# A change to a kernel

A Trainium2 kernel in Tile. Each change is traced through the code before it is run; then its result is given, and at the end why.

## The inputs

From the reference program:

~~~python
D_MODEL = 1024
BATCH = 1
SEQ = 1024
DEPTH = 1
MIX_WIDTH = D_MODEL
PLE_DIM = 256
DA_WIDTH = MIX_WIDTH // 2
DA_HEADS = 4
DA_V_DIM = DA_WIDTH // DA_HEADS
DA_HEAD_DIM = DA_V_DIM // 2
ROT_DIM = DA_HEAD_DIM // 4
ROPE_THETA = 500000.0
Q_BLOCK = 128
HG_WIDTH = MIX_WIDTH - DA_WIDTH
HG_HEADS = 4
HG_KEY_DIM = HG_WIDTH // HG_HEADS
HG_VAL_DIM = HG_WIDTH // HG_HEADS
CHUNK = 64
D_FF = 2816
CONV_WIDTH = 3
EPS = 1e-6
IN_SPLIT_SIZES = (
    DA_HEADS * 2 * DA_HEAD_DIM,
    DA_HEADS * 2 * DA_HEAD_DIM,
    DA_HEADS * DA_V_DIM,
    HG_HEADS * HG_KEY_DIM,
    HG_HEADS * HG_KEY_DIM,
    HG_HEADS * HG_KEY_DIM,
    HG_HEADS * HG_VAL_DIM,
    HG_HEADS * HG_VAL_DIM,
)
IN_COLS = sum(IN_SPLIT_SIZES)
IN_SPLIT_POINTS = tuple(int(c) for c in np.cumsum(IN_SPLIT_SIZES)[:-1])
HEAD_DIM = 64
CONV_HEADS = 4
ATTN_HEADS = 8
SGU_HEADS = 4
CONV_W = CONV_HEADS * HEAD_DIM
ATTN_W = ATTN_HEADS * HEAD_DIM
SGU_W = SGU_HEADS * HEAD_DIM
D_MIX = CONV_W + ATTN_W + SGU_W
def setup_inputs(seed=0):
    out = dict(first_inputs(seed))
    for name, value in second_inputs(seed + 1).items():
        if name != "x":
            out[name + "_2"] = value
    return out
def setup_inputs(seed=0):
    import zlib
    import numpy as np
    out = dict(_drawn_inputs(seed))
    spreads = {}
    factors = {'lam_q1': 64.0,
     'hg_lb_gamma': 3.104,
     'ffn_conv_b': 5.149,
     'norm_ple_g': 6.537,
     'q_norm_g_2': 5.144,
     'k_norm_g_2': 7.132,
     'sgu_norm_g_2': 6.376,
     'sgu_b_2': 4.696,
     'norm3_g_2': 36.358}
    for name, (base, spread) in spreads.items():
        noise = np.random.default_rng([zlib.crc32(name.encode()), seed]).standard_normal(out[name].shape)
        drawn = base * np.exp(spread * noise) if base else spread * noise
        out[name] = jnp.asarray(drawn.astype(out[name].dtype))
    for name, factor in factors.items():
        out[name] = (out[name] * factor).astype(out[name].dtype)
    return out
~~~

## The kernel

This version passes the check below. Parts that the changes do not touch are left out, as marked.

~~~python
from contextlib import ExitStack
import numpy as np
import concourse.bass as bass
from concourse import mybir
F32 = mybir.dt.float32
F32R = mybir.dt.float32r
I32 = mybir.dt.int32
U8 = mybir.dt.uint8
AF = mybir.ActivationFunctionType
ALU = mybir.AluOpType
AX = mybir.AxisListType
PSUM = bass.MemoryType.PSUM
# ... lines 13 to 15 left out
D = 1024
KD = 8
# ... lines 18 to 24 left out
LAT = dict(stack=0, da_head=0, da_t=724, da_step=3405, da_end=0, hg_load=2324, hg_q=2358, hg_gate=12790,
# ... lines 26 to 30 left out
A_BASE = dict(q=0, k=4, v=8, hq=12, hm=16, hn=20, vh=24, hg=28)
A_ORDER = [(k[:-1], int(k[-1])) for k in (
    "q0 k0 hq0 v0 q1 k1 hg0 v2 q3 q2 hq1 hg1 k2 vh0 hn0 k3 "
    "vh2 hm0 hm1 hg2 hq3 hm2 hq2 hn1 hn2 hm3 hg3 hn3").split()]
B_BASE = dict(b=0, c=2, h=4, q=6, k=10, s=14, u=18, w=20)
B_ORDER = [(k[:-1], int(k[-1])) for k in (
    "q0 k0 u0 s2 q1 w0 u1 s0 b1 h0 k1 b0 c0 k2 c1 q2 "
    "h1 k3 q3").split()]
COLS = {}
# ... lines 40 to 48 left out
def weight_order():
# ... lines 50 to 64 left out
    parts = []
    for n in FF_PARTS:
        parts.append(list(range(k, k + n)))
# ... lines 68 to 70 left out
    for j, n in enumerate(FF_PARTS):
# ... lines 72 to 75 left out
    for j in range(len(parts)):
        upto = parts[j][-1] + 1
        if j + 1 < len(parts):
            upto += 1
        while emitted < upto:
# ... lines 81 to 122 left out
class Kern:
    def __init__(self, tc, aps, dbg=None, upto=None):
# ... lines 125 to 134 left out
        self.halt = next(i for i, e in enumerate(self.seq) if e[0] == "w_ff2")
# ... lines 136 to 144 left out
    def U(self, name, dt=F32):
        return self.upool.tile([P, S], dt, tag="u", name=name)
    def col(self, name, i=0):
        o, _ = COLS[name]
        return self.cols[:, o + i:o + i + 1]
    def _w_dma(self, pool=None):
        mat, b, _ = self.seq[self.ndma]
# ... lines 152 to 155 left out
    def _w_slots(self):
        out, c = [], 0
        for i, (_, _, n) in enumerate(self.seq):
# ... lines 159 to 163 left out
    def _w_split(self, using):
# ... lines 165 to 168 left out
        raw = self.raws.pop(i)
        nc.scalar.activation(out=self.WH[:, s], in_=raw, func=AF.Copy)
        eng = nc.vector if i % 8 == 7 or i < 3 or self.fast else nc.gpsimd
        eng.tensor_tensor(out=self.WL[:, s], in0=raw, in1=self.WH[:, s].bitcast(F32), op=ALU.subtract)
        self.nsplit += 1
        return True
    def w_use(self, mat, b, n=1, ahead=2):
# ... lines 176 to 179 left out
        while ahead and self.ndma <= min(self.nsplit + 1, last):
            self._w_dma()
        for j in range(i, min(i + n + ahead, last + 1)):
            if j < i + n:
                using.add(self.ring[j])
            elif j == i + n + BRK and not (n == 1 and self.seq[j - 1][2] == 2):
                break
            if self.nsplit == j:
                while self.ndma <= j:
# ... lines 189 to 193 left out
    def run_hooks(self, now=False):
        if self.hooks and (now or not self.ordered):
            self.hooks.pop(0)()
            self.log("h")
    def strip(self, s, off, KT, xH, xL, evac, alloc=None, wide=None):
        nc = self.nc
        both = wide() if wide else None
        for h in range(2):
            hs = slice(h * 512, (h + 1) * 512)
            ps = both[:, hs] if wide else (alloc or self.ps_d)()
# ... lines 204 to 217 left out
            if not wide:
                evac(h, ps)
            elif h:
                evac(0, both[:, 0:512])
                evac(1, ps)
            yield 1300
    def token_pair(self, s, xH, xL, evac):
        nc = self.nc
        for t in range(8):
            ps = self.ps_d()[:, 0:256]
            ts = slice(t * P, (t + 1) * P)
            i = 0
            for k in range(KD):
# ... lines 231 to 241 left out
            evac(t, ps)
            yield 24 * 109
    def ps_d(self):
# ... lines 245 to 250 left out
    def merge_in(self, order, *chains):
        chains = dict(zip("012", map(iter, chains)))
        def piece(c):
# ... lines 254 to 257 left out
            r = next(chains[c], None) if c in chains else WAIT
# ... lines 259 to 266 left out
        while chains:
# ... lines 268 to 270 left out
    def merge(self, dense, *aux):
# ... lines 272 to 275 left out
        while more or live:
            ran = False
            for e in live:
                if e[0] <= now:
                    r = next(e[1], None)
                    if r != WAIT:
                        self.log("12"[list(aux).index(e[1])])
                    if r is None:
                        live.remove(e)
                    elif r == WAIT:
# ... lines 286 to 293 left out
            r = next(dense, None) if more and hold <= now else WAIT
# ... lines 295 to 298 left out
            elif isinstance(r, tuple):
                hold = now + r[1]
            elif r != WAIT:
# ... lines 302 to 306 left out
    W_CLASS = dict(P1="11", P2="21", P3="22", P4="T4", P5="T1", P6="T2", P7="T3")
    def wino_begin(self, units, lead):
# ... lines 309 to 315 left out
        for i, (u, k) in enumerate(order):
# ... lines 317 to 321 left out
        self.wq = dict(units=units, order=order, sts=[{} for _ in units], n=0, slot=lambda i: (first + i) % 8, loads=loads, lead=lead)
    def wino_ready(self, upto):
        q = self.wq
        def load(upto):
            while q["loads"] and q["loads"][0][0] <= upto:
                _, u, key = q["loads"].pop(0)
                mat, b = q["units"][u]
                t = self.U("raw_b") if key == "b" else self.rawpool.tile([P, 1024], F32, tag="raw", name="raw_a")
                self.nc.sync.dma_start(out=t, in_=self.aps[mat][b + (key == "b")])
                q["sts"][u][key] = t
                t = None
# ... lines 333 to 361 stand in the diff
        elif k == "P4":
            src = b[:, hi]
        else:
            src = st["s3"][:, hi]
        WH, WL = (w.rearrange("p r (h c) -> p (r h) c", h=2)[:, slot] for w in (self.WH, self.WL))
        nc.scalar.activation(out=WH, in_=src, func=AF.Copy)
        eng = nc.gpsimd if k in ("P1", "P2") and not self.fast else nc.vector
        eng.tensor_tensor(out=WL, in0=src, in1=WH.bitcast(F32), op=ALU.subtract)
        if k == "P5":
            st["s"] = st["a"] = None
        elif k == "P4":
# ... lines 373 to 379 stand in the diff
        n = len(order)
        WH, WL = (w.rearrange("p r (h c) -> p (r h) c", h=2) for w in (self.WH, self.WL))
        ps = {}
        last = len(q["units"]) - 1
        for i, (u, k) in enumerate(order):
            self.wino_ready(i)
            slot = q["slot"](i)
            own = {"P1": "a", "P6": "a", "P7": "a", "P4": "a", "P2": "b", "P5": "d", "P3": "d"}[k]
            fresh = k in ("P1", "P2", "P5")
            if fresh:
                ps[u, own] = banks[own]()
            bank = ps[u, own]
            cls = X[self.W_CLASS[k]]
            for j in range(4):
                wh, wl = WH[:, slot, j * P:(j + 1) * P], WL[:, slot, j * P:(j + 1) * P]
                h, l = cls[j][:, 0:512], cls[j][:, 512:1024]
                for e, (x, y) in enumerate(((wh, h), (wl, h), (wh, l))):
                    nc.tensor.matmul(bank, x, y, start=(fresh and j == 0 and e == 0), stop=(j == 3 and e == 2), skip_group_check=True)
            cls = h = l = None
            if u == last:
                X.pop(self.W_CLASS[k])
            evac(u, k, bank)
            if k in ("P2", "P4", "P3"):
# ... lines 403 to 411 stand in the diff
    def rstd_a(self, a, y, u):
        nc = self.nc
        nc.scalar.activation(out=y, in_=a, func=AF.Ln)
        nc.scalar.activation(out=y, in_=y, func=AF.Exp, scale=-0.5)
        nc.scalar.activation(out=u, in_=y, func=AF.Square, scale=0.5 ** 0.5)
    def rstd_b(self, a, y, u):
        nc = self.nc
        nc.vector.scalar_tensor_tensor(out=u, in0=u, scalar=-1.0, in1=a, op0=ALU.mult, op1=ALU.mult)
        nc.vector.scalar_tensor_tensor(out=y, in0=u, scalar=1.5, in1=y, op0=ALU.add, op1=ALU.mult)
    def set_ln(self):
        if self.aset != "ln":
# ... lines 423 to 428 left out
    def sum_steps(self, sq, width, out, ones, gap, apply=None):
        nc = self.nc
        halves = [slice(h * 512, (h + 1) * 512) for h in range(2)]
        self.set_ln()
        ps = self.ps_n()
        for hs in halves:
            nc.tensor.matmul(ps[:, hs], ones, sq[:, hs], start=True, stop=True)
        a, y, u = sq, out, self.U("rs_u")
        for hs in halves:
            nc.vector.tensor_scalar(out=a[:, hs], in0=ps[:, hs], scalar1=1.0 / width, scalar2=EPS, op0=ALU.mult, op1=ALU.add)
            self.rstd_a(a[:, hs], y[:, hs], u[:, hs])
        yield 1716, gap
        for hs in halves:
            self.rstd_b(a[:, hs], y[:, hs], u[:, hs])
            if apply is not None:
                apply(hs)
    def head_norm(self, x, width, ones, apply):
# ... lines 446 to 448 left out
        R = self.U("hn_R")
        yield from self.sum_steps(sq, width, R, ones, LAT["n_r"], lambda hs: apply(R, hs))
        yield 0, 0
    def hook_steps(self, steps):
        def go():
            if next(steps, None) is not None:
                self.hooks.append(go)
        self.hooks.append(go)
    def norm_tile(self, st, m, xm, gname):
        late = self.norm_parts(st, m, xm, gname)
        if "late" in st:
            st.pop("late")()
        st["late"] = late
        self.norm_square(st, m, xm)
        if m == KD - 1:
            st.pop("late")()
    def norm_parts(self, st, m, xm, gname):
        nc = self.nc
        g = self.col(gname, m)
        H = self.U(f"xH{m}", F32R)
        L = self.U(f"xL{m}", F32R)
        nc.scalar.activation(out=H, in_=xm, func=AF.Copy, scale=g)
        st["H"].append(H)
# ... lines 472 to 478 stand in the diff
            nc.scalar.activation(out=st["acc"], in_=xm, func=AF.Square)
        else:
            sq = self.U("sq")
# ... lines 482 to 488 stand in the diff
        nc = self.nc
        lo, hi = slice(0, 512), slice(512, 1024)
        X, late = st["X"], st["late"]
        i = m // 2
        nc.sync.dma_start(out=spill, in_=xm)
        t = self.U("xg")
        nc.scalar.activation(out=t, in_=xm, func=AF.Copy, scale=self.col(gname, m))
        def high(cls, src):
            c = self.U("x" + cls, F32R)
            nc.scalar.activation(out=c[:, lo], in_=src, func=AF.Copy)
            X.setdefault(cls, []).append(c)
# ... lines 500 to 515 stand in the diff
            st["even"] = t
            return
        w = dict(e=st.pop("even"), t=t)
        def t2():
# ... lines 520 to 548 stand in the diff
        nc.scalar.activation(out=H, in_=x, func=AF.Copy)
        (eng or nc.vector).tensor_tensor(out=L, in0=x, in1=H.bitcast(F32), op=ALU.subtract)
        return H, L
    def build(self):
        tc, nc = self.tc, self.nc
        with ExitStack() as ctx:
            pool = lambda name, bufs, **kw: ctx.enter_context(tc.tile_pool(name=name, bufs=bufs, **kw))
            cst = pool("cst", 1)
            self.rawpool = pool("raw", 2)
            ring = pool("ring", 1)
            self.upool = pool("u", 41)
            self.spool = pool("s", 1)
# ... lines 561 to 585 left out
    def consts(self):
# ... lines 587 to 597 left out
        nc.vector.tensor_reduce(out=sm, in_=pr, axis=AX.X, op=ALU.add)
# ... lines 599 to 601 left out
        nc.vector.tensor_tensor(out=self.nlam, in0=sm[:, 1:2], in1=sm[:, 0:1], op=ALU.subtract)
# ... lines 603 to 605 left out
        o, _ = COLS["gamma"]
# ... lines 607 to 610 left out
        for l in range(2):
            nc.vector.tensor_tensor(out=e[:, :, l], in0=gm[:, :, l], in1=mx, op=ALU.subtract)
# ... lines 613 to 651 left out
    def scale_tables(self):
        nc = self.nc
        nc.gpsimd.tensor_tensor(out=self.SR, in0=self.SR, in1=self.R, op=ALU.mult)
        nc.gpsimd.tensor_tensor(out=self.CR, in0=self.CR, in1=self.R, op=ALU.mult)
    def r_columns(self):
        nc = self.nc
        ps = self.ps_n()
        for t in range(8):
            ts = slice(t * P, (t + 1) * P)
            nc.tensor.transpose(ps[:, ts], self.R[:, ts], self.ident)
        nc.vector.tensor_copy(out=self.Rc, in_=ps.rearrange("p (t c) -> p t c", t=8)[:, :, 0])
        self.done.add("Rc")
    def block1_mix(self):
# ... lines 665 to 668 left out
        with tc.tile_pool(name="psA", bufs=1, space=PSUM) as psA:
            self.ps_o = self.ps_t = lambda: psA.tile([P, 512], F32, tag="t", name="ps_t", bufs=2)
            self.ps_s = self.ps_n = lambda: psA.tile([P, 1024], F32, tag="s", name="ps_s", bufs=2)
            self.ones = self.cst.tile([P, P], F32, name="ones")
            nc.vector.memset(self.ones, 1.0)
            self.one_col = self.ones[:, 0:1]
            self.Rc = self.cst.tile([P, 8], F32, name="Rc")
            ps = self.ps_t()[:, 0:P]
            for i in range(16):
                nc.tensor.matmul(ps, self.ones, self.ones, start=True, stop=True)
            ps = None
            self.set_ln()
            st = dict(H=[], L=[])
            xt = []
            for m in range(KD):
# ... lines 684 to 693 left out
            self.st = dict(H=[], L=[])
# ... lines 695 to 700 left out
    def dense_mix(self, st, xt):
        nc = self.nc
        for m in range(KD):
# ... lines 704 to 706 left out
            if m > 1:
                self.norm_square(st, m - 2, xt[m - 2], nc.vector)
        for m in range(KD - 2, KD):
            self.norm_square(st, m, xt[m], nc.vector)
# ... lines 711 to 716 left out
    def dense_in(self, st):
        nc = self.nc
        xH, xL = st.pop("H"), st.pop("L")
# ... lines 720 to 724 left out
        def rope(key):
            raw = self.raw_qk[key]
            while not rots:
                yield 0, 0
            rot = rots.pop(0)
# ... lines 730 to 737 left out
            self.done.add(key)
        def qk_evac(key):
            raw = self.raw_qk[key] = self.U("raw_" + key)
            def evac(h, ps):
                nc.scalar.copy(out=raw[:, h * 512:(h + 1) * 512], in_=ps)
                if h:
                    self.hook_steps(rope(key))
            return evac
        def qk(c, key):
            return self.strip(self.w_use("w_in", c), 0, KD, xH, xL, qk_evac(key))
        def first(cs, keys):
            ss = self.first_slots
            wide = self.ps_s()
            ps = [[wide[:, 0:512], wide[:, 512:1024]], [self.ps_d(), self.ps_d()]]
            for k in range(KD):
                for s_, p in zip(ss, ps):
                    wh, wl = self.WH[:, s_, k * P:(k + 1) * P], self.WL[:, s_, k * P:(k + 1) * P]
                    for h in range(2):
                        hs = slice(h * 512, (h + 1) * 512)
                        for i, (a, b) in enumerate(((wh, xH[k]), (wl, xH[k]), (wh, xL[k]))):
                            nc.tensor.matmul(p[h], a, b[:, hs], start=(k == 0 and i == 0), stop=(k == KD - 1 and i == 2))
            mine, self.hooks = self.hooks, [self.r_columns, self.rope_tables, self.scale_tables, self.consts]
            for key, p in reversed(list(zip(keys, ps))):
                ev = qk_evac(key)
# ... lines 762 to 769 left out
        def v_da(j):
            def evac(t, ps):
                nc.scalar.activation(out=self.vda[t][:, j * 256:(j + 1) * 256], in_=ps, func=AF.Copy, scale=self.Rc[:, t:t + 1])
            while "Rc" not in self.done:
                yield WAIT
            yield from self.token_pair(self.w_use("w_in", 8 + 2 * j, 2), xH, xL, evac)
# ... lines 776 to 778 left out
        def v_hg(j):
            dst = []
            def evac(t, ps):
# ... lines 782 to 786 left out
            while "Rc" not in self.done:
                yield WAIT
            yield from self.token_pair(self.w_use("w_in", 24 + 2 * j, 2), xH, xL, evac)
        def hg(c, i):
            box = []
            def evac(h, ps):
# ... lines 793 to 795 left out
                nc.vector.tensor_tensor(out=box[0][:, hs], in0=ps, in1=self.R[:, hs], op=ALU.mult)
                if h:
                    nc.sync.dma_start(out=self.scr_hg[i], in_=box[0])
            return self.strip(self.w_use("w_in", c), 0, KD, xH, xL, evac)
# ... lines 800 to 802 left out
        for n, (kind, i) in enumerate(A_ORDER[2:]):
# ... lines 804 to 812 left out
            if kind == "vh":
                yield from v_hg(i // 2)
                key, full = "hv", 2
            else:
                yield from hg(c, 4 * i + ("hq", "hm", "hn", "hg").index(kind))
                key, full = f"hg{i}", 4
            count[key] = count.get(key, 0) + 1
            if count[key] == full:
                self.done.add(key)
    def stack(self, src, scale, roles, out):
        nc = self.nc
        lo = self.U("stk_lo", F32R) if roles == "stationary" else None
        for m in range(2):
            a, b = slice(64 * m, 64 * m + 64), slice(64 - 64 * m, 128 - 64 * m)
            H = self.U(f"stk{m}", F32R)
            nc.scalar.activation(out=H[a], in_=src[a], func=AF.Copy, scale=scale)
            L = lo if lo is not None else self.U(f"stkl{m}", F32R)
            nc.vector.scalar_tensor_tensor(
                out=L[a], in0=src[a], scalar=scale, in1=H[a].bitcast(F32), op0=ALU.mult, op1=ALU.subtract)
            nc.gpsimd.dma_start(out=H[b], in_=L[a] if lo is not None else H[a])
            if lo is not None:
# ... lines 834 to 838 left out
    def diff_attention(self):
# ... lines 840 to 842 left out
        def finish(h, o_raw):
            def apply(R, hs):
                nc.vector.scalar_tensor_tensor(out=o_raw[:, hs], in0=o_raw[:, hs], scalar=self.g08, in1=R[:, hs], op0=ALU.mult, op1=ALU.mult)
# ... lines 846 to 848 left out
            return self.head_norm(o_raw, P, self.ones, apply)
# ... lines 850 to 869 left out
        def back(n):
            while len(pend) > n:
                pd = pend.pop(0)
# ... lines 873 to 880 left out
        for h in range(4):
            while not {f"q{h}", f"k{h}", "consts"} <= self.done:
                yield WAIT
            A, B = [], []
            yield from self.stack(self.raw_qk.pop(f"q{h}"), 0.125, "stationary", A)
            yield from back(1)
            yield from self.stack(self.raw_qk.pop(f"k{h}"), 1.0, "moving", B)
# ... lines 888 to 891 left out
            for i in range(8):
                while "vda" not in self.done:
                    yield WAIT
                pd = pend.pop(0) if len(pend) == 2 else None
# ... lines 896 to 902 left out
                for m in range(2):
                    sc = self.ps_s()
                    for hf in range(2):
                        hs = slice(hf * 512, (hf + 1) * 512)
                        nc.tensor.matmul(sc[:, hs], A[m][:, qs], B[m][0][:, hs], start=True, stop=False)
                        nc.tensor.matmul(sc[:, hs], A[m][:, qs], B[m][1][:, hs], start=False, stop=True)
                    nc.vector.tensor_reduce(out=nm[:, m:m + 1], in_=sc, axis=AX.X, op=ALU.max, negate=True)
# ... lines 910 to 926 left out
                if ended is not None:
                    if i > 0 and next(ended, None) is None:
# ... lines 929 to 931 left out
        A = B = None
# ... lines 933 to 939 left out
    def hgrn(self):
        nc = self.nc
        while "da_s" not in self.done or "hv" not in self.done:
# ... lines 943 to 955 left out
        def gather(K, Q, m):
            out = []
            for X, left, right in ((K, "N", "M"), (Q, "M", "N")):
                x = self.U("gather")
                xv = x.rearrange("p (b two m) -> p b two m", two=2, m=m)
                for side, d in enumerate((left, right)):
                    v = X[d].rearrange("p (b two m) -> p b two m", two=2, m=m)[:, :, side]
# ... lines 963 to 965 left out
        def fin(h, o_raw, sg):
            parts = []
            def apply(R, hs):
                nc.vector.tensor_tensor(out=o_raw[:, hs], in0=o_raw[:, hs], in1=R[:, hs], op=ALU.mult)
                if h > 1:
                    if not parts:
                        parts.extend((self.U(f"oh{h}H", F32R), self.U(f"oh{h}L", F32R)))
                    H, L = parts
                    nc.scalar.activation(out=H[:, hs], in_=o_raw[:, hs], func=AF.Copy)
                    nc.vector.tensor_tensor(out=L[:, hs], in0=o_raw[:, hs], in1=H[:, hs].bitcast(F32), op=ALU.subtract)
                if hs.start:
                    self.dbg(f"o_hg{h}", [o_raw])
                    self.oT[4 + h] = tuple(parts) or o_raw
                    self.done.add(f"ohg{h}")
            steps = self.head_norm(o_raw, P, self.ones, apply)
            yield next(steps)
# ... lines 982 to 998 left out
        tail = loaded = ahead = None
        for h in range(4):
# ... lines 1001 to 1038 left out
            for li, m in enumerate(LEVELS):
# ... lines 1040 to 1052 left out
                if tail is not None and li > 0 and next(tail, None) is None:
                    tail = None
# ... lines 1055 to 1109 left out
            tail = fin(h, o_raw, sg)
# ... lines 1111 to 1113 left out
    def add_x(self, m):
        def evac(h, ps):
# ... lines 1116 to 1118 left out
    def dense_out(self):
        nc = self.nc
        self.x = []
        def load_x():
            m = len(self.x)
            if m < KD:
                self.x.append(self.U(f"xr{m}"))
                nc.sync.dma_start(out=self.x[m], in_=self.aps["xT"][m])
        while "da" not in self.done:
            yield WAIT
        for h in range(4):
            t = self.U("oda")
            nc.sync.dma_start(out=t, in_=self.scr_oda[h])
            self.oT[h] = self.split(t, f"od{h}", eng=nc.gpsimd if h % 2 else nc.vector)
        t = None
        load_x()
        load_x()
        yield 0, LAT["out"]
        blk = 0
        for j, ks in enumerate(([0, 1, 2, 3], [4, 5], [6, 7])):
            if j:
                while f"ohg{2 * j - 1}" not in self.done:
                    yield WAIT
                split = False
                for k in ks:
                    if not isinstance(self.oT[k], tuple):
                        self.oT[k] = self.split(self.oT[k], f"oh{k}", eng=nc.gpsimd if k % 2 else nc.vector)
                        split = True
                if j < 2 and split:
                    yield 0, LAT["out_hg"]
            n = len(ks)
            for b in range(n):
                s = self.w_use("w_out", blk)
                blk += 1
                for i in range(8 // n):
                    m = 8 // n * b + i
                    yield from self.strip(s, i * n * P, n, [self.oT[k][0] for k in ks], [self.oT[k][1] for k in ks], self.add_x(m))
                    load_x()
                    if j == 2:
                        self.norm_tile(self.st, m, self.x[m], "ffn_g")
            for k in ks:
                self.oT.pop(k)
    def ffn1(self):
        tc, nc = self.tc, self.nc
        with tc.tile_pool(name="psF", bufs=1, space=PSUM) as psF:
            self.ps_n = lambda: psF.tile([P, 1024], F32, tag="n", name="ps_n")
            al = lambda: psF.tile([P, 512], F32, tag="f", name="ps_f", bufs=4)
            self.merge(self.dense_ffn1(al))
        self.dbg("x_ffn", self.x)
    def dense_ffn1(self, al):
# ... lines 1169 to 1171 left out
        def gate_up(m):
            a = self.U("a")
            ge = self.U("ge")
            def evac_a(h, ps):
                nc.vector.tensor_tensor(out=a[:, h * 512:(h + 1) * 512], in0=ps, in1=self.R[:, h * 512:(h + 1) * 512], op=ALU.mult)
                if h:
# ... lines 1178 to 1182 left out
                    nc.gpsimd.tensor_tensor(out=ge, in0=ge, in1=self.R, op=ALU.mult)
            def evac_u(h, ps):
                hs = slice(h * 512, (h + 1) * 512)
                nc.vector.tensor_tensor(out=ge[:, hs], in0=ps, in1=ge[:, hs], op=ALU.mult)
                if h:
                    f[m] = self.split(ge, f"f{m}")
            yield from self.strip(self.w_use("w_gate", m), 0, KD, xH, xL, evac_a, al)
            yield from self.strip(self.w_use("w_up", m), 0, KD, xH, xL, evac_u, al)
        nst = dict(H=[], L=[])
        emitted, k0, blk = 0, 0, 0
        for j, n in enumerate(FF_PARTS):
            last = j == len(FF_PARTS) - 1
            upto = k0 + n + (0 if last else 1)
            while emitted < upto:
# ... lines 1197 to 1204 left out
            for b in range(n):
                s = self.w_use("w_down", blk)
                blk += 1
                for i in range(per):
                    m = b * per + i
                    yield from self.strip(s, i * n * P, n, hs, ls, self.add_x(m))
                    if last:
                        self.norm_tile(nst, m, self.x[m], "ple_g")
            for k in range(k0, k0 + n):
                f.pop(k)
            k0 += n
        self.st = nst
    def load_p(self, name):
        ps = []
        for k in range(2):
            t = self.U("pT")
            self.nc.sync.dma_start(out=t, in_=self.aps[name][k])
            ps.append(self.split(t, f"p{k}", eng=self.nc.gpsimd))
        return [a for a, _ in ps], [b for _, b in ps]
    def gate_strip(self, mat, m, al):
        nc = self.nc
        gt = self.U(f"gate{m}")
        def evac(h, ps):
            hs = slice(h * 512, (h + 1) * 512)
            nc.vector.tensor_tensor(out=gt[:, hs], in0=ps, in1=self.R[:, hs], op=ALU.mult)
            if h:
                self.act(AF.Sigmoid, out=gt, in_=gt)
        return gt, self.strip(self.w_use(mat, m), 0, KD, self.st["H"], self.st["L"], evac, al)
    def ple_strip(self, s, off, m, gt, pH, pL, after, alloc=None, wide=None, halves=False):
        nc = self.nc
        def evac(h, ps):
# ... lines 1236 to 1240 left out
            elif h:
                nc.vector.tensor_tensor(out=self.x[m], in0=self.x[m], in1=gt, op=ALU.add)
                after(m)
        return self.strip(s, off, 2, pH, pL, evac, alloc, wide)
    def ple1_mix2(self):
        tc, nc = self.tc, self.nc
        self.scr_x = self.dram.tile([KD + 1, P, 1024], F32, name="scr_x")
        self.scr_y = self.dram.tile([7, P, 1024], F32, name="scr_y")
        self.scr_f = self.dram.tile([NFF2 + KD, P, 1024], F32, name="scr_f")
# ... lines 1250 to 1262 left out
    def dense_ple1(self):
        nc = self.nc
        pH, pL = self.load_p("pT")
        self.acc = [self.U("acc0"), self.U("acc1")]
        self.more_ps = self.ps_t
        xH, xL = [], []
        first = [[self.ps_d, self.ps_d], [self.ps_t, self.ps_t]]
        late = []
        def after(m):
# ... lines 1272 to 1275 left out
            else:
                split(m)
                while late:
                    late.pop()()
                late.append(squares(m, x))
        def squares(m, x):
            sqs = []
            for j in range(2):
                sc = self.col("fin_g", m) if j else 1.0
                sqs.append(self.U("sq") if m else self.acc[j])
                nc.scalar.activation(out=sqs[j], in_=x, func=AF.Square, scale=sc)
            def add():
                for j in range(2 if m else 0):
                    eng = nc.gpsimd if m in (4, 5, 6) or (j and m < KD - 1) else nc.vector
                    eng.tensor_tensor(out=self.acc[j], in0=self.acc[j], in1=sqs[j], op=ALU.add)
            return add
        def split(m):
            g = self.fg1[:, m:m + 1]
            H, L = self.U(f"xH{m}", F32R), self.U(f"xL{m}", F32R)
            nc.scalar.activation(out=H, in_=self.x[m], func=AF.Copy, scale=g)
            nc.vector.scalar_tensor_tensor(out=L, in0=self.x[m], scalar=g, in1=H.bitcast(F32), op0=ALU.mult, op1=ALU.subtract)
            xH.append(H)
            xL.append(L)
            self.x[m] = None
        def ahead(k):
            for s_, p in zip(ss, first):
                wh, wl = self.WH[:, s_, k * P:(k + 1) * P], self.WL[:, s_, k * P:(k + 1) * P]
                for h in range(2):
# ... lines 1304 to 1306 left out
                    for i, (a, b) in enumerate(((wh, xH[k]), (wl, xH[k]), (wh, xL[k]))):
                        nc.tensor.matmul(p[h], a, b[:, hs], start=(k == 0 and i == 0), stop=(k == KD - 1 and i == 2))
        def early():
            split(0)
            split(1)
            while self.ndma <= self.nsplit:
# ... lines 1313 to 1316 left out
        for b in range(2):
            for m in range(5 * b, 5 + 3 * b):
                gt, g = self.gate_strip("w_pgate", m, None)
                if m == KD - 1:
# ... lines 1321 to 1325 left out
            if b:
                self.st = None
                self.more_ps = None
                assert all(k not in "sw" for k, _ in B_ORDER[:2])
# ... lines 1330 to 1332 left out
                split(2)
                split(3)
            for j in range(4):
                yield from self.ple_strip(s, j * 256, 4 * b + j, gts.pop(0), pH, pL, after, wide=self.ps_s)
                if b:
                    ahead(j)
        late.pop()()
        for k in range(4, KD):
# ... lines 1341 to 1347 left out
    def norm_R2(self):
        nc = self.nc
        self.R = self.U("R2")
# ... lines 1351 to 1355 left out
        a0, a1 = self.acc
        self.acc = None
        for hs in halves:
            nc.tensor.matmul(ps[:, hs], self.ones, a1[:, hs], start=True, stop=False)
            nc.tensor.matmul(ps[:, hs], eps, a0[:, hs], start=False, stop=True)
        y, u = self.R, self.U("rs_u")
        for hs in halves:
            nc.vector.tensor_scalar(out=a1[:, hs], in0=ps[:, hs], scalar1=1.0 / D, scalar2=EPS * EPS, op0=ALU.mult, op1=ALU.add)
# ... lines 1364 to 1366 left out
        def first_only():
            R1 = self.U("R1")
            yield from self.sum_steps(a0, D, R1, self.ones, 0)
            nc.sync.dma_start(out=self.scr_x[KD], in_=R1)
# ... lines 1371 to 1373 left out
    def dense_in2(self):
# ... lines 1375 to 1387 left out
        def scaled(key, after):
            t = self.U("p_" + key)
            def evac(h, ps):
                hs = slice(h * 512, (h + 1) * 512)
                nc.vector.tensor_tensor(out=t[:, hs], in0=ps, in1=self.R[:, hs], op=ALU.mult)
                if h:
                    after(t)
            return evac
# ... lines 1396 to 1404 left out
        def c_v():
            cv.extend(self.U(f"cv{i}") for i in range(2))
            def evac(t, ps):
# ... lines 1408 to 1410 left out
            while "Rc" not in self.done:
                yield WAIT
            yield from self.token_pair(self.w_use("w_in2", 20, 2), xH, xL, evac)
            self.hooks.append(cv_norm)
        vsb = []
        def v_sb(j):
# ... lines 1417 to 1419 left out
            def evac(t, ps):
# ... lines 1421 to 1424 left out
            while "Rc" not in self.done:
                yield WAIT
            yield from self.token_pair(self.w_use("w_in2", 14 + 2 * j, 2), xH, xL, evac)
            self.done.add(f"vsb{j}")
        def cv_norm():
            cs = self.U("cvs")
            ss, y, t = (cs[:, 32 * i:32 * (i + 1)].rearrange("p (t g) -> p t g", t=8) for i in range(3))
            for i in range(2):
                sq = self.U("sq")
                nc.gpsimd.tensor_tensor(out=sq, in0=cv[i], in1=cv[i], op=ALU.mult)
                nc.vector.tensor_reduce(out=ss[:, 4 * i:4 * i + 4], in_=sq.rearrange("p (t g e) -> p t g e", t=4, g=4), axis=AX.X, op=ALU.add)
# ... lines 1436 to 1449 left out
        def sgu_try():
            for j in sorted(cu):
# ... lines 1452 to 1464 left out
        def sgu(j):
# ... lines 1466 to 1473 left out
            nc.gpsimd.tensor_tensor(out=y, in0=y, in1=cu.pop(j), op=ALU.mult)
# ... lines 1475 to 1477 left out
        def head_qk(key, gname):
            def after(t):
                def apply(R, hs):
                    nc.vector.scalar_tensor_tensor(out=t[:, hs], in0=t[:, hs], scalar=self.col(gname), in1=R[:, hs], op0=ALU.mult, op1=ALU.mult)
                    if hs.start:
                        self.raw_qk[key] = t
                        self.done.add(key)
                self.hook_steps(self.head_norm(t, 64, self.bd, apply))
            return scaled(key, after)
# ... lines 1487 to 1493 left out
        def conv(j):
            ac, ah, ab = (cin.pop((k, j)) for k in "chb")
# ... lines 1496 to 1518 left out
        for kind, i in B_ORDER[2:]:
            if kind == "w":
                yield from c_v()
            elif kind == "s":
                yield from v_sb(i // 2)
            else:
                yield from self.strip(self.w_use("w_in2", B_BASE[kind] + i), 0, KD, xH, xL, evac_of(kind, i), wide=wide)
# ... lines 1526 to 1529 left out
    def dense_out2(self):
        nc = self.nc
        y = {}
        for j in range(4):
            while f"y{j}" not in self.done:
# ... lines 1535 to 1537 left out
            y[j] = self.split(t, f"y{j}", eng=nc.gpsimd if j % 2 else nc.vector)
        while "R1" not in self.done:
            yield WAIT
        R1 = self.U("R1")
        nc.sync.dma_start(out=R1, in_=self.scr_x[KD])
        self.x = []
        def load_x():
            m = len(self.x)
            if m < KD:
                self.x.append(self.U(f"xr{m}"))
                nc.sync.dma_start(out=self.x[m], in_=self.scr_x[m])
                nc.vector.scalar_tensor_tensor(out=self.x[m], in0=self.x[m], scalar=self.col("fin_g", m), in1=R1, op0=ALU.mult, op1=ALU.mult)
        load_x()
        load_x()
        yield 0, LAT["out2"]
        for b in range(4):
            s = self.w_use("w_out2", b)
            for j in range(2):
                yield from self.strip(s, j * 512, 4, [y[k][0] for k in range(4)], [y[k][1] for k in range(4)], self.add_x(2 * b + j))
                load_x()
        R1 = None
        y.clear()
        nst = dict(X={}, late=[])
        for part in range(2):
            ks = [2 * part, 2 * part + 1]
            for k in ks[:2 - part]:
                while f"yb{k}" not in self.done:
                    yield WAIT
                t = self.U("yld")
                nc.sync.dma_start(out=t, in_=self.scr_y[4 + k])
                self.yT[k] = self.split(t, f"yb{k}", eng=nc.gpsimd)
            while f"yb{2 * part + 1}" not in self.done:
                yield WAIT
            if part:
                self.vsb = t = None
            for b in range(2):
                s = self.w_use("w_out2", 4 + 2 * part + b)
# ... lines 1575 to 1577 left out
                for j in range(4):
                    m = 4 * b + j
                    yield from self.strip(s, j * 256, 2, [self.yT[k][0] for k in ks], [self.yT[k][1] for k in ks], self.add_x(m))
                    if part == 1:
                        self.wino_tile(nst, m, self.x[m], "n2_g", self.scr_f[NFF2 + m])
# ... lines 1583 to 1585 left out
            for k in ks:
                self.yT.pop(k)
        self.st = nst
    def stick_breaking(self):
# ... lines 1590 to 1606 left out
        def product():
# ... lines 1608 to 1616 left out
            if i == 7:
                self.dbg(f"y_b{p}", [yb])
                if p == 3:
                    self.yT[p] = self.split(yb, f"yb{p}")
# ... lines 1621 to 1624 left out
        def drain(left):
            while len(queue) > left or len(turned) > 1:
                if len(turned) > 1:
                    yield product(), 0
                else:
                    u = queue.pop(0)
# ... lines 1631 to 1633 left out
        for p in range(4):
            while f"q{p}" not in self.done or f"k{p}" not in self.done:
                yield WAIT
            A, B = [], []
            yield from self.stack(self.raw_qk.pop(f"q{p}"), 0.125, "stationary", A)
            yield from drain(2)
            yield from self.stack(self.raw_qk.pop(f"k{p}"), 1.0, "moving", B)
            yield from drain(0)
            yield 0, LAT["sb_head"]
            while "vsb0" not in self.done or "vsb1" not in self.done:
                yield WAIT
            yb = self.U("yb")
            for i in range(8):
                n = 8 - i
                w = n * P
                for a in range(2):
                    pd = queue.pop(0) if len(queue) > SB_LAG else None
# ... lines 1651 to 1653 left out
                    for c0 in range(0, w, 512):
                        cn = min(512, w - c0)
                        for part in range(2):
                            nc.tensor.matmul(z[:, c0:c0 + cn], A[a][:, i * P:(i + 1) * P], B[a][part][:, i * P + c0:i * P + c0 + cn],
# ... lines 1658 to 1665 left out
                    queue.append(dict(p=p, i=i, n=n, W=beta, y=yb))
# ... lines 1667 to 1672 left out
                    yield 0, LAT["sb"] + LAT["sb_w"] * w / 1024
        A = B = None
        yield 0, LAT["sb"]
        yield from drain(0)
    def ffn2(self):
        tc, nc = self.tc, self.nc
        with tc.tile_pool(name="psH", bufs=1, space=PSUM) as psH:
            self.ps_n = lambda: psH.tile([P, 1024], F32, tag="n", name="ps_n")
            al = lambda: psH.tile([P, 512], F32, tag="f", name="ps_f", bufs=4)
            self.ff1(al)
            self.merge(self.dense_ff2())
        self.dbg("x_ffn2", self.x)
# ... lines 1685 to 1692 stand in the diff
        self.x = []
        def evac(u, k, ps):
            R = lambda hs: self.R[:, hs]
            e = live.setdefault(u, {})
            if k == "P1":
                e["y0"] = self.U("fr")
                nc.scalar.copy(out=e["y0"][:, lo], in_=ps)
            elif k == "P2":
                nc.vector.tensor_tensor(out=e["y0"][:, lo], in0=ps, in1=e["y0"][:, lo], op=ALU.add)
            elif k == "P6":
                e["u"] = self.U("u23")
                nc.scalar.copy(out=e["u"][:, lo], in_=ps)
            elif k == "P5":
                e["d"] = ps
            elif k == "P7":
                nc.scalar.copy(out=e["u"][:, hi], in_=ps)
                e["y1"] = self.U("fr")
                nc.vector.tensor_tensor(out=e["y1"][:, hi], in0=e.pop("d"), in1=e["u"][:, hi], op=ALU.add)
            elif k == "P4":
                nc.vector.scalar_tensor_tensor(out=e["y1"][:, lo], in0=ps, scalar=0.0, in1=R(lo), op0=ALU.max, op1=ALU.mult)
                nc.vector.scalar_tensor_tensor(out=e["y1"][:, hi], in0=e["y1"][:, hi], scalar=0.0, in1=R(hi), op0=ALU.max, op1=ALU.mult)
                done(2 * u + 1, e.pop("y1"))
            else:
                nc.vector.tensor_tensor(out=e["y0"][:, hi], in0=ps, in1=e.pop("u")[:, lo], op=ALU.add)
                nc.vector.scalar_tensor_tensor(out=e["y0"], in0=e["y0"], scalar=0.0, in1=self.R, op0=ALU.max, op1=ALU.mult)
                done(2 * u, e.pop("y0"))
        def done(m, y):
# ... lines 1720 to 1743 stand in the diff
            self.x.append(self.U(f"xr{m}"))
# ... lines 1745 to 1757 stand in the diff
            for b in range(4):
                s = self.w_use("w_ff2", 4 * j + b)
                self.ff_load(4 * j + 4 + b)
                for i in range(2):
                    m = 2 * b + i
                    self.load_x()
                    yield from self.strip(s, i * 512, 4, [f[k][0] for k in ks], [f[k][1] for k in ks], self.add_x(m))
                    if last:
                        self.norm_tile(nst, m, self.x[m], "n3_g")
                if b and not last:
                    parts(4 * j + 3 + b)
            if not last:
                parts(4 * j + 7)
            for k in ks:
                f.pop(k)
        self.st = nst
    def ple2(self):
        tc, nc = self.tc, self.nc
        with tc.tile_pool(name="psI", bufs=1, space=PSUM) as psI:
            self.ps_n = lambda: psI.tile([P, 1024], F32, tag="n", name="ps_n")
            al = lambda: psI.tile([P, 512], F32, tag="f", name="ps_f", bufs=4)
            self.merge(self.dense_ple2(al))
    def dense_ple2(self, al):
# ... lines 1781 to 1783 left out
        for b in range(2):
            gts = []
            for m in range(4 * b, 4 * b + 4):
                gt, g = self.gate_strip("w_pgate2", m, al)
# ... lines 1788 to 1790 left out
            for j, gt in enumerate(gts):
                yield from self.ple_strip(s, j * 256, 4 * b + j, gt, pH, pL, out, al, halves=4 * b + j == KD - 1)
# ... lines 1793 to 1798 left out
def _parts(w, parts):
    out, k = [], 0
    for n in parts:
        a = w[k * P:(k + n) * P].reshape(n, P, KD, P).transpose(2, 1, 0, 3)
# ... lines 1803 to 1806 left out
def _constants():
    ident = np.eye(P, dtype=np.float32)
    sign = np.ones((P, 1), np.float32)
# ... lines 1810 to 1817 left out
    for m in LEVELS:
        same = (s // (2 * m)) == (t // (2 * m))
        left, right = (s // m) % 2 == 0, (t // m) % 2 == 1
        masks.append(same & (left == right))
# ... lines 1822 to 1864 left out
def kernel(**inputs):
# ... lines 1866 to 1871 left out
    aps["yT"] = nc.dram_tensor("yT", (KD, P, S), F32, kind="ExternalOutput").ap()
# ... lines 1873 to 1876 left out
    y = np.asarray(r.results[0]["yT"]).reshape(D, S)
    return np.ascontiguousarray(y.T[::-1])[None]
~~~

## The check

Each version is built for the chip and then run in the instruction-level simulator with its race detector on. The run must end, and the outputs must be finite and agree with the reference within bounds. A version can fail by a data race, a semaphore race, a deadlock, NaN or inf, wrong values, a read of memory that it has not written, or a refusal by the build. The simulator fills memory that was never written with NaN and refuses most reads of bytes that still belong to an earlier tile. Tile gives a tile its slot at its first write; tiles of one tag take their slots in the order in which the code first writes them, while other ready work may be reordered; a deadlock over slots is found when the kernel is built. The race detector takes semaphore waits and drains, with what follows from them, as order. Queue order serves between TensorE's matmuls and transposes, except in the row-tile case below; on another engine it does not order a compute instruction's write after an earlier compute instruction's read, whatever the distance. It also counts as data races, when nothing orders them, two engines on one PSUM bank and 32-partition quadrant, reads included; two matmuls from different row tiles of one tiling mode into one bank and quadrant; and two Pool instructions in which different Q7 cores both read or both write the same 16 partitions, the cores being counted from each operand's start partition. A wait on an engine's compute instruction covers its earlier compute instructions. Most reads of SBUF or PSUM bytes last written under another tensor's name are refused, padding included.

## Change 1, to the kernel above

~~~diff
--- before.py
+++ after.py
@@ -333,29 +333,29 @@
         while q["n"] <= min(upto, len(q["order"]) - 1):
             u, k = q["order"][q["n"]]
             load(q["n"])
-            self.wino_prepare(q["sts"][u], q["slot"](q["n"]), k)
+            self.wino_prepare(q["sts"][u], q["slot"](q["n"]), k, self.nc.vector if u < 2 else self.nc.gpsimd)
             if k == "P2" and u < q["lead"]:
                 q["sts"][u]["a"] = None
             load(q["n"] + 3)
             q["n"] += 1
-    def wino_prepare(self, st, slot, k):
+    def wino_prepare(self, st, slot, k, eng):
         nc = self.nc
         lo, hi = slice(0, 512), slice(512, 1024)
         a, b = st.get("a"), st.get("b")
-        pool_sub = lambda out, x, y, op: nc.gpsimd.tensor_tensor(out=out, in0=x, in1=y, op=op)
+        diff = lambda out, x, y, op: eng.tensor_tensor(out=out, in0=x, in1=y, op=op)
         if k == "P1":
             src = a[:, lo]
         elif k == "P2":
             src = a[:, hi]
         elif k == "P6":
             st["s"] = s = self.U("S12")
-            pool_sub(s[:, lo], b[:, lo], b[:, hi], ALU.add)
-            pool_sub(s[:, hi], s[:, lo], a[:, lo], ALU.subtract)
+            diff(s[:, lo], b[:, lo], b[:, hi], ALU.add)
+            diff(s[:, hi], s[:, lo], a[:, lo], ALU.subtract)
             src = s[:, hi]
         elif k == "P5":
             st["s3"] = s = self.U("S34")
-            pool_sub(s[:, lo], a[:, lo], b[:, lo], ALU.subtract)
-            pool_sub(s[:, hi], a[:, hi], st["s"][:, hi], ALU.subtract)
+            diff(s[:, lo], a[:, lo], b[:, lo], ALU.subtract)
+            diff(s[:, hi], a[:, hi], st["s"][:, hi], ALU.subtract)
             src = st["s"][:, lo]
         elif k == "P7":
             src = st["s3"][:, lo]
@@ -373,7 +373,7 @@
             st["b"] = None
         elif k == "P3":
             st["s3"] = None
-    def wino(self, X, banks, evac, late, tail=None):
+    def wino(self, X, banks, evac, step, tail=None):
         nc = self.nc
         q = self.wq
         order = q["order"]
@@ -403,9 +403,7 @@
                 ps.pop((u, own))
             bank = None
             self.run_hooks()
-            for _ in range(2):
-                if late:
-                    late.pop(0)()
+            step(i)
             self.wino_ready(i + 7)
             if tail is not None:
                 tail(n - 1 - i)
@@ -472,7 +470,7 @@
         st["L"].append(L)
         return lambda: nc.vector.scalar_tensor_tensor(
             out=L, in0=xm, scalar=g, in1=H.bitcast(F32), op0=ALU.mult, op1=ALU.subtract)
-    def norm_square(self, st, m, xm, eng=None):
+    def norm_square(self, st, m, xm, eng=None, hook=True):
         nc = self.nc
         if m == 0:
             st["acc"] = self.U("acc")
@@ -482,7 +480,7 @@
             nc.scalar.activation(out=sq, in_=xm, func=AF.Square)
             eng = eng or (nc.vector if m == KD - 1 else nc.gpsimd)
             eng.tensor_tensor(out=st["acc"], in0=st["acc"], in1=sq, op=ALU.add)
-        if m == KD - 1:
+        if m == KD - 1 and hook:
             self.R = None
             self.hooks.append(lambda: self.norm_R(st))
     def wino_tile(self, st, m, xm, gname, spill):
@@ -500,16 +498,15 @@
         def low(cls, src):
             c = X[cls][i]
             nc.vector.tensor_tensor(out=c[:, hi], in0=src, in1=c[:, lo].bitcast(F32), op=ALU.subtract)
-        def parts(cls, src):
-            high(cls, src)
-            low(cls, src)
         sub = lambda out, x, y: nc.vector.tensor_tensor(out=out, in0=x, in1=y, op=ALU.subtract)
-        if "low" in st:
+        if m % 2 and m > 1:
+            self.wino_step(st)
+        elif "low" in st:
             st.pop("low")()
         cls = "21" if m % 2 else "11"
         high(cls, t[:, lo])
         st["low"] = lambda: low(cls, t[:, lo])
-        self.norm_square(st, m, xm)
+        self.norm_square(st, m, xm, hook=False)
         if m == KD - 1:
             st.pop("low")()
         if m % 2 == 0:
@@ -520,29 +517,47 @@
             w["A"] = self.U("tA")
             sub(w["A"][:, lo], w["e"][:, hi], w["e"][:, lo])
             sub(w["A"][:, hi], w["t"][:, hi], w["A"][:, lo])
-            parts("T2", w["A"][:, hi])
+            high("T2", w["A"][:, hi])
         def t1():
-            parts("T1", w["A"][:, lo])
+            high("T1", w["A"][:, lo])
             w["B"] = self.U("tB")
             sub(w["B"][:, hi], w["t"][:, lo], w["A"][:, hi])
+        def t1_low():
+            low("T1", w["A"][:, lo])
             w["A"] = None
         def t3():
             sub(w["B"][:, lo], w["t"][:, hi], w["e"][:, hi])
             w["e"] = None
-            parts("T3", w["B"][:, lo])
-        def t4():
-            parts("T4", w["B"][:, hi])
+            high("T3", w["B"][:, lo])
+        def t4_low():
+            low("T4", w["B"][:, hi])
             w["B"] = None
-        def t22():
-            parts("22", w["t"][:, hi])
+        def t22_low():
+            low("22", w["t"][:, hi])
             w["t"] = None
-        for c, f in enumerate((t2, t1, t3, t4, t22)):
+        for c, f in enumerate((
+                (t2, lambda: low("T2", w["A"][:, hi])), (t1, t1_low), (t3, lambda: low("T3", w["B"][:, lo])),
+                (lambda: high("T4", w["B"][:, hi]), t4_low), (lambda: high("22", w["t"][:, hi]), t22_low))):
             late.append((c, i, f))
+    def wino_step(self, st):
+        late = st["late"]
+        f = None
+        if late:
+            f = min(late, key=lambda e: e[:2])
+            late.remove(f)
+            f[2][0]()
+        if "low" in st:
+            st.pop("low")()
+        if f:
+            st["low"] = f[2][1]
     def norm_R(self, st):
         R = self.U("R")
         for _ in self.sum_steps(st.pop("acc"), D, R, self.ones, 0):
             pass
         self.R = R
+    def norm_steps(self, st):
+        R = self.R = self.U("R")
+        yield from self.sum_steps(st.pop("acc"), D, R, self.ones, 0)
     def split(self, x, name, scale=None, eng=None):
         nc = self.nc
         H, L = self.U(name + "H", F32R), self.U(name + "L", F32R)
@@ -1685,8 +1700,15 @@
     def ff1(self, al):
         nc = self.nc
         X = self.st["X"]
-        late = [f for _, _, f in sorted(self.st["late"], key=lambda e: e[:2])]
+        st = self.st
         self.st = None
+        norm = self.norm_steps(st)
+        def step(i):
+            for _ in range(2):
+                if st["late"] or "low" in st:
+                    self.wino_step(st)
+            if i in (6, 8):
+                next(norm, None)
         lo, hi = slice(0, 512), slice(512, 1024)
         live = {}
         self.fl = []
@@ -1720,24 +1742,30 @@
             nc.scalar.activation(out=y, in_=y, func=AF.Square)
             nc.sync.dma_start(out=self.scr_f[m], in_=y)
         def tail(left):
-            if left == 5:
+            if left == 8:
                 self.halt = len(self.seq)
                 self._w_dma()
                 self._w_dma()
-            if left == 3:
-                self.ff_load(0)
-                self.ff_load(1)
+            if left == 7:
+                for k in range(4):
+                    self.ff_load(k)
+                self.load_x()
+            if left in (3, 2):
+                for k in range(2):
+                    self.ff_part(2 * (3 - left) + k)
+                self.load_x()
             if left == 1:
                 self._w_split(set())
-                self.ff_load(2)
-                self.ff_load(3)
-                self.load_x()
-        self.wino(X, dict(a=al, b=self.ps_d, d=self.ps_d), evac, late, tail)
+        self.f = {}
+        self.wino(X, dict(a=al, b=self.ps_d, d=self.ps_d), evac, step, tail)
     def ff_load(self, k):
         if k == len(self.fl) and k < NFF2:
             t = self.U("fl")
             self.nc.sync.dma_start(out=t, in_=self.scr_f[k])
             self.fl.append(t)
+    def ff_part(self, k):
+        self.f[k] = self.split(self.fl[k], f"f{k}", eng=self.nc.gpsimd if k % 4 == 3 and k > 3 else self.nc.vector)
+        self.fl[k] = None
     def load_x(self):
         m = len(self.x)
         if m < KD:
@@ -1745,13 +1773,8 @@
             self.nc.sync.dma_start(out=self.x[m], in_=self.scr_f[NFF2 + m])
     def dense_ff2(self):
         nc = self.nc
-        f = {}
-        def parts(k):
-            f[k] = self.split(self.fl[k], f"f{k}", eng=nc.gpsimd if k % 4 == 3 else nc.vector)
-            self.fl[k] = None
+        f, parts = self.f, self.ff_part
         nst = dict(H=[], L=[])
-        for k in range(4):
-            parts(k)
         for j in range(8):
             last = j == 7
             ks = range(4 * j, 4 * j + 4)
~~~

### Trace

1. The hunks in the diff's order.
 - `wino_ready`/`wino_prepare`: the differences for `S12` and `S34` go to `nc.vector` for units 0 and 1, otherwise to `nc.gpsimd`.
 - `wino`: a callback `step(i)` replaces popping two entries of `late`.
 - `norm_square`: a `hook` flag decides whether the norm hook is queued.
 - `wino_tile`: `parts` is removed, and each late piece becomes a pair (high, low). An odd `m` above 1 calls `wino_step`. The tiles are the `X` classes, `tA`, `tB` and `xg`, all of tag "u".
 - New `wino_step`: runs one high, then the pending low, and keeps the new low in `st["low"]`.
 - New `norm_steps`: `norm_R` as a generator.
 - `ff1`: `step` drives `wino_step` and the norm; `tail` loads and splits earlier; `self.f` is set there.
 - `ff_part` replaces the local `parts`; `dense_ff2` no longer splits the first four.

2. Engine choice in `wino_prepare`. Operands are `a`, `b` and `s`, all SBUF tiles starting at partition 0 (`raw_a`, `raw_b`, `S12`, `S34`). VectorE accepts `tensor_tensor` add and subtract on SBUF, and both inputs start in quadrant 0. Tile builds the waits between the vector write of `s` and its later readers. The only printed call passes `eng`. This place closes.

3. What a class tile must contain. In `wino`, `h, l = cls[j][:, 0:512], cls[j][:, 512:1024]`, and the third product of each `j` is `(wh, l)`. So every one of the four tiles of every class needs columns 0 to 511 from `high` (`c[:, lo]`) and columns 512 to 1023 from `low` (`c[:, hi]`). `high` writes only `lo`. Before the change `parts` ran both in one call, so a late piece could not have one without the other. Now the two halves are separate calls, and the question is whether each low survives until it is called.

4. `wino_tile` by hand, first trips.
 - m=0: the `if` is false, and no `low` is in `st`. `high("11", ...)`, then `st["low"]` = low of "11", i=0. The tile is kept as `even` and the call returns.
 - m=1: `m % 2 and m > 1` is false, so the `elif` runs the low of "11". `high("21", ...)`, and `st["low"]` = low of "21", i=0. Then the five pairs (0..4, 0) join `late`.
 - m=2: even, so the `elif` runs the low of "21", i=0. `st["low"]` = low of "11", i=1.

5. m=3, the first trip through the new branch. `self.wino_step(st)` takes `min(late, key=lambda e: e[:2])`, which is (0, 0), the T2 pair of i=0. It removes it and calls `f[2][0]()`, which is `t2`: it makes `tA` and calls `high("T2", ...)`. Then `st.pop("low")()` runs the low of "11", i=1. Then `st["low"] = f[2][1]`, the low of T2 for i=0. Back in `wino_tile`, the lines that follow are `high(cls, t[:, lo])` and `st["low"] = lambda: low(cls, t[:, lo])`. Is the T2 low called between these two assignments? The printed lines between them are `cls = "21" if m % 2 else "11"` and the `high` call. Neither pops `low`. The hunk prints this run without a gap, so no unseen line lies between. The only reference to that low callable is overwritten, since the tuple was already removed from `late`.

6. Middle and last trips.
 - m=4: the `elif` runs whatever `low` is, which is "21" of i=1, not T2.
 - m=5: `late` holds (1..4, 0) and (0..4, 1). The minimum is (0, 1), T2 of i=1; its high runs, and its low is overwritten by the low of "21".
 - m=7: the minimum is (0, 2), T2 of i=2, with the same loss. Then `if m == KD - 1: st.pop("low")()` runs the low of "21", i=3, and leaves nothing behind.
 - So three T2 lows, i=0, 1 and 2, are dropped. Afterwards `late` has 20 - 3 = 17 pairs, the first being (0, 3).

7. Could a later line write those halves? In `ff1`, `step` calls `wino_step` twice per `i`, working through the 17 pairs and the last pending low: 18 calls, i=0 to 8. There each call pops the previous low before storing the new one, and nothing else assigns `st["low"]`, so T2 i=3 and the classes T1, T3, T4 and "22" get both halves. The T2 tiles of i=0..2 get no second write: `low` with `cls` "T2" appears only in the dropped lambdas, and no printed line addresses `X["T2"][j][:, 512:1024]` as an output otherwise.

8. Who reads them? `W_CLASS` maps P6 to "T2". For every P6 entry, `cls = X["T2"]`, and for j=0, 1, 2 the matmul with e=2 reads `cls[j][:, 512:1024]` as the moving operand. These are tiles of tag "u", named "xT2", in slots of a pool with 41 slots. By this stage of the kernel the slots have been used many times, so the bytes were last written under another tile's name, or never. The simulator refuses either read. The read is unconditional: the values of the inputs and the schedule do not enter.

9. The norm. `norm_steps` is first advanced after step i=6 and again after i=8; `self.R` is set at the first. An `evac` of P4 or P3 uses `self.R`. Whether such an entry falls before i=9 depends on `order`, built in `wino_begin`, whose lines are left out, so it is not decided here. `st.pop("acc")` finds the accumulator that `norm_square` left. `hook=False` keeps `norm_R` from popping it first.

10. `ff1` tail. At left 7 four `fl` tiles and one `xr` tile are made; at left 3 `ff_part(0)`, `ff_part(1)` run; at left 2 `ff_part(2)`, `ff_part(3)`. Each `fl` exists before its part. `self.fl[k] = None` keeps list length, so `ff_load`'s `k == len(self.fl)` still counts on. Whether `done` has already spilled `scr_f[0..3]` rests on unit order, but these are the products of units 0 and 1, and Tile tracks the DRAM tile. `self.f` is set before `wino` runs, and `dense_ff2` takes it over. The slot total here would need `order` and the left-out parts, so it cannot be formed. The four tiles of each class are last read in the last unit, one class after another, which frees four tiles at a time, so no clear cycle shows.

11. Weighing. A slot deadlock at build and an early use of `self.R` stay undecided, on lines left out. The lost T2 lows follow from printed lines alone: three half tiles are never written, and the first P6 product reads them. A NaN or wrong value would need that read to be permitted; the check refuses it at the read. The forecast is a refused read of memory that this version did not write, at the matmul `(wh, l)` of P6 with j=0.

Verdict before the run: it reads memory that it has not written, or goes out of bounds (chance of passing: 3 in 100).

### Result

The version read memory that it had not written, or went out of bounds.

~~~text
RuntimeError: Attempt to read data for sbuf tensor xT2_15234 (id: 1164) accessed memory that's potentially conflicting with
  - y1L_13779 (line 146, 
~~~

## Trying a fix

Step 5 found this fault, and step 6 its repeats. The message's `xT2_15234` (id 1164) is a T2 class tile. The conflicting `y1L_13779` is the slot's earlier tile, and line 146 is the `return` in `U`. The message is cut there. Each pending low must run before `st["low"]` is reassigned.

~~~diff
--- before.py
+++ after.py
@@ -506,4 +506,6 @@
         cls = "21" if m % 2 else "11"
         high(cls, t[:, lo])
+        if "low" in st:
+            st.pop("low")()
         st["low"] = lambda: low(cls, t[:, lo])
         self.norm_square(st, m, xm, hook=False)
~~~

At m=3, 5 and 7 the T2 low now runs after its high, while `w["A"]` is still held, so all four T2 tiles get both halves. At other trips nothing is pending and the guard is idle. No tile is added, and the failing version already built, so a slot deadlock is unlikely. The remaining risk is an `evac` of P4 or P3 before `R` is finished at i=8, which rests on the left-out order. Chance of passing: 88 in 100.

The patched version passed the check.

The run confirms that running the pending low before the reassignment cures the fault: all four T2 tiles get both halves. It does not show which place in `order` each P4 or P3 has, though it passed with `norm_steps` as the change wrote it; the patched version was not run on a chip. The patch gives up one thing: at m=3, 5 and 7 the T2 low runs in the same trip as its high, not after a later one. It keeps the rest of the change.

## Why change 1 failed

The deciding rule is that most reads of SBUF or PSUM bytes last written under another tensor's name are refused. It comes from the check. Before the change `parts` ran `high` and `low` in one call, so no late piece could lose its second half. That the product `(wh, l)` of P6 is the reader is likely, since no instruction is printed. By the code, a chip would multiply stale y1L bytes into P6, so it would be harmed too (not run).

The trace in hindsight. The forecast was right. Step 5 decided it, and the counts of steps 6 and 7 hold. Of step 8's two cases, the message shows bytes that still belong to an earlier tile. Steps 9 and 10 left the use of `self.R` and the slot total open on left-out lines; the patched version keeps both, so they caused no failure there. The choice of j=0 for the first refused read is not shown by the message.

To carry over. When one call that writes both halves of a tile is split into an immediate part and a deferred part kept in a single variable, check every assignment to that variable for a pending callable that has not yet run.
